# A change to a kernel

A Trainium2 kernel in Tile. Each change is traced through the code before it is run; then its result is given, and at the end why.

## The inputs

From the reference program:

~~~python
D_MODEL = 1024
BATCH = 1
SEQ = 512
DEPTH = 1
DEC_BATCH = 8
DEC_SEQ = 4
PAST_LEN = 4096
PAGE_SIZE = 128
N_RET_HEADS = 4
RET_HEAD_DIM = 256
D_RET = N_RET_HEADS * RET_HEAD_DIM
CHUNK = 128
D_CONV = D_MODEL
CONV_WIDTH = 31
N_MEM = 256
N_XA_HEADS = 4
XA_HEAD_DIM = 256
D_XA = N_XA_HEADS * XA_HEAD_DIM
N_BRANCH = 3
D_FF = 4 * D_MODEL
ROPE_BASE = 10000.0
EPS = 1e-6
D_IN = 4 * D_RET + 2 * D_CONV + D_XA + N_BRANCH * D_MODEL
SPLITS = (D_RET, 2 * D_RET, 3 * D_RET, 4 * D_RET, 4 * D_RET + 2 * D_CONV, 4 * D_RET + 2 * D_CONV + D_XA)
kernel_name = "gated_retention_conformer_memory_decoder_step"
_first_inputs = setup_inputs
_narrow_inputs = setup_inputs
~~~

The reference program's inputs, by name, type and shape:

~~~text
x_prompt: float32 [1, 512, 1024]
x_sample: float32 [8, 4, 1024]
mem_prompt: float32 [1, 256, 1024]
state_ret: float32 [1, 8, 4, 256, 256]
state_conv: float32 [1, 8, 30, 1024]
cache_mem_k: float32 [1, 8, 256, 4, 256]
cache_mem_v: float32 [1, 8, 256, 4, 256]
g_mix: float32 [1, 1024]
w_in: float32 [1, 1024, 10240]
ret_gn_g: float32 [1, 1024]
conv_w: float32 [1, 31, 1024]
conv_b: float32 [1, 1024]
conv_ln_g: float32 [1, 1024]
conv_ln_b: float32 [1, 1024]
w_conv_out: float32 [1, 1024, 1024]
w_out: float32 [1, 1024, 1024]
g_ffn: float32 [1, 1024]
w_up: float32 [1, 1024, 4096]
w_down: float32 [1, 4096, 1024]
g_mem: float32 [1, 1024]
w_mem_kv: float32 [1, 1024, 2048]
g_final: float32 [1024]
~~~

## The kernel

This version passes the check below. Parts that the changes do not touch are left out, as marked.

~~~python
from contextlib import ExitStack
import numpy as np
import concourse.bacc as bacc
import concourse.bass as bass
import concourse.tile as tile
from concourse import mybir
from concourse.bass_utils import run_bass_kernel_spmd
from concourse.masks import make_identity
F32 = mybir.dt.float32
F32R = mybir.dt.float32r
AF = mybir.ActivationFunctionType
ALU = mybir.AluOpType
AX = mybir.AxisListType
P = 128
D = 1024
NC8 = 8
SEQ = 512
NB = 8
NS = 4
TS = NB * NS
T = SEQ + TS
HALF = T // 2
NH = 4
NM = 256
CW = 31
EXT = CW - 1
XS = EXT + NS
NFF = 32
EPS = 1e-6
SCALE = 1.0 / 16.0
TAIL = EXT + NB * XS
SC_OFF = (0, 512, 896, 1152)
SC_W = 1280
VEC = {n: 8 * i for i, n in enumerate(
    ["g_mix", "gn", "conv_b", "ln_g", "ln_b", "g_ffn", "g_mem", "g_final"])}
NVEC = 64 + 8 * CW
C_KDEC = 0
C_GQ = 16
C_PAR = 20
C_G4 = 22
NCC = 26
GLU_AT = [2, 4, 8, 14, 20, 26, 33, 40]
NT = 7
WARM = 12
MARGIN = 1200
UPD3 = 1
SLOT = dict(m1=1, m2=3, m3=2, m4=7, m5=4, m6=5, m7=6)
ORDER = (1, 0, 3, 2)
PE_NS = dict(xa1=(4500, 3), xa2=(1100, 3), xa3=(4500, 3), xa4=(220, 1), ret_k=(1100, 3), ret_scores=(3200, 4),
             ret_intra_s=(850, 1), ret_v=(1100, 3), ret_o=(5600, 3), ret_state=(2600, 1), ret_back=(1100, 3),
             ret_upd=(430, 2), ln_mean=(900, 2), ln_var=(900, 2), ffn_scale=(900, 2), final=(900, 1))
def _free(ap):
    n = 1
    for s in ap.shape[1:]:
        n *= s
    return n
class Builder:
    def __init__(self, ctx, tc, a, o):
        self.tc, self.nc, self.a, self.o = tc, tc.nc, a, o
        self.sb = ctx.enter_context(tc.tile_pool(name="sb", bufs=1))
        self.phase = tc.tile_pool(name="mix", bufs=1)
        self.mx = self.phase.__enter__()
        self.ps = ctx.enter_context(tc.tile_pool(name="ps", bufs=1, space=bass.MemoryType.PSUM))
        self.posts = {}
        self.loaded = {}
        self.taps = []
        self.later = []
        self.dve_ns = 0.0
        self.pe_ns = 0.0
        self.uid = 0
        self.quota = 99
        self.nt = NT
        self.second = False
    def second_phase(self):
        self.phase.__exit__(None, None, None)
        self.phase = self.tc.tile_pool(name="ffn", bufs=1, reuse_waits="tile")
        self.mx = self.phase.__enter__()
        self.nt = 4
        self.second = True
    def name(self, s):
        self.uid += 1
        return f"{s}_{self.uid}"
    def big(self, s, shape, dt=F32):
        return self.sb.tile(shape, dt, name=self.name(s), tag="B", bufs=7)
    def tmp(self, s, n=T, dt=F32):
        return self.mx.tile([P, n], dt, name=self.name(s), tag="T", bufs=self.nt)
    def small(self, s, dt=F32):
        return self.mx.tile([P, 2 * P], dt, name=self.name(s), tag="U", bufs=3)
    def const(self, s, shape, dt=F32):
        pool = self.sb if s in ("vecs", "epsc", "ident", "ones") else self.mx
        return pool.tile(shape, dt, name=s, tag=s)
    def bank(self, s):
        return self.ps.tile([P, 512], F32, name=self.name(s), tag="ax", bufs=4)
    def v(self, fn, out, *args, **kw):
        n = _free(out)
        self.dve_ns += 75 + n * {"tensor_scalar": 0.55, "reciprocal": 6.3}.get(fn, 1.05)
        return getattr(self.nc.vector, fn)(out, *args, **kw)
    def tt(self, out, x, y, op):
        self.v("tensor_tensor", out, x, y, op=op)
    def stt(self, out, x, s, y, op0, op1):
        self.v("scalar_tensor_tensor", out, x, s, y, op0=op0, op1=op1)
    def act(self, out, x, f, **kw):
        self.nc.scalar.activation(out, x, f, **kw)
    def split(self, hi, lo, src):
        self.nc.scalar.copy(hi, src)
        yield
        self.tt(lo, src, hi, ALU.subtract)
    def tap(self):
        self.quota -= 1
        self.taps.pop(0)[1]()
    def run(self, jobs, end=None):
        def lazy(j):
            g = j()
            if g is not None:
                yield from g
        gens = [lazy(j) for j in jobs]
        while gens:
# ... lines 118 to 124 left out
    def mm3(self, out, wh, wl, xh, xl, start, stop):
        mm = self.nc.tensor.matmul
        mm(out, wh, xh, start=start, stop=False)
        mm(out, wh, xl, start=False, stop=False)
        mm(out, wl, xh, start=False, stop=stop)
    def vec(self, n, j):
        return self.vecs[:, VEC[n] + j: VEC[n] + j + 1]
    def post(self, t, fn, ns=0, banks=1):
        self.posts.setdefault(t, []).append((fn, ns, banks))
    @staticmethod
    def two(ap):
        return ap.rearrange("p (a b) -> p a b", a=2)
    def load(self, t):
# ... lines 138 to 142 left out
        if self.second:
            self.loaded[t] = []
            for k in ks:
                raw = self.mx.tile([P, 4, P], F32, name=self.name("raw"), tag="rawh", bufs=4)
# ... lines 147 to 153 left out
        elif w == "w_mem_kv" and idx % 6 > 1:
            if idx % 2 == 0:
                self.pair = self.mx.tile([P, 2, 2, 4, P], F32, name=self.name("raws"), tag="S8", bufs=2)
            raw = self.pair[:, idx % 2]
        else:
            raw = self.mx.tile([P, 2, 4, P], F32, name=self.name("raw"), tag="raw", bufs=2)
        self.nc.sync.dma_start(out=raw[:, :len(ks)], in_=src[:, ks[0]:ks[-1] + 1])
        self.loaded[t] = [raw[:, i] for i in range(len(ks))]
    def prep(self, t):
# ... lines 163 to 166 left out
        for raw in raws:
            hi = self.sb.tile([P, 4, P], F32R, name=self.name("whi"), tag="whi", bufs=4)
            lo = self.sb.tile([P, 4, P], F32R, name=self.name("wlo"), tag="wlo", bufs=4)
# ... lines 170 to 172 left out
        for raw, (hi, lo) in zip(raws, parts):
            yield
            self.tt(lo, raw, hi, ALU.subtract)
    def pe_cost(self, t):
        c = self.chunks[t]
        return len(c["hs"]) * len(c["ks"]) * 12 * (115 if c["n"] > 256 else 109)
    def up_rhs(self, h, k, s):
        return self.hs[k % 4][:, h, 2 * (k // 4) + s]
    def group_rhs(self, g):
        a = self.ag[g]
        return lambda h, k, s: a[:, h, k, s * HALF:(s + 1) * HALF]
    def pair_step(self, t):
# ... lines 185 to 188 left out
        def product(n, out, start):
            wh, wl = wts[n]
            for i in range(4):
                for w, h in ((wh, 0), (wh, 1), (wl, 0)):
                    mm(out, w[:, i], xs[i][:, h, SLOT[n]], start=(start and i == 0 and w is wh and h == 0),
                       stop=(i == 3 and w is wl), skip_group_check=True)
        s12, s3 = self.tmp("s12"), self.tmp("s3", HALF)
        s1, s2 = s12[:, :HALF], s12[:, HALF:]
        put = c["put"]
        product("m1", p, True)
        self.nc.scalar.copy(s1, p)
        self.units(1)
        product("m6", q, True)
        self.tt(s2, q, s1, ALU.add)
        self.units(1)
        product("m5", r, True)
        self.units(1)
        self.run([lambda: self.prep(t + 2), lambda: self.prep(t + 3)])
        self.load_to(t + 6)
        self.units(1)
        product("m7", q, False)
        self.tt(s3, q, s1, ALU.add)
        put(3, r, s3)
        self.units(1)
        product("m2", p, False)
        put(0, p, None)
        self.units(1)
        product("m4", q, False)
        put(2, q, s1)
        low = c["evac"](1)
        self.units(1)
        product("m3", r, False)
        put(1, r, s2)
        low()
# ... lines 223 to 226 left out
    def load_to(self, t):
        while self.loads <= t:
            self.load(self.loads)
            self.loads += 1
    def units(self, n):
        for _ in range(n):
            next(self.wgen, None)
    def quarter(self, u, i):
        if u < 16:
            t = self.mx.tile([P, 4, P], F32, name=self.name("rq"), tag="rq%d" % i, bufs=1)
            src = self.a["w_up"][2 * u + i // 2].rearrange("p (s k) c -> p s k c", s=2)[:, i % 2]
        else:
            t = self.mx.tile([P, 4, P], F32, name=self.name("rq"), tag="rq%d" % (i % 4), bufs=1)
            src = self.a["w_down"][24 + i][:, 4:8]
        self.nc.sync.dma_start(out=t, in_=src)
        self.rq[(u, i)] = t
    def high(self, src):
        hi = self.mx.tile([P, 4, P], F32R, name=self.name("sh"), tag="sh", bufs=8)
        lo = self.mx.tile([P, 4, P], F32R, name=self.name("sl"), tag="sl", bufs=8)
        self.nc.scalar.copy(hi, src)
        return src, hi, lo
    def low(self, s):
        src, hi, lo = s
        self.tt(lo, src, hi, ALU.subtract)
        return hi, lo
    def weights(self):
        for u in range(2, 16):
            a11, a12, a21, a22 = [self.rq[(u, i)] for i in range(4)]
            s3, s2 = [self.mx.tile([P, 4, P], F32, name=self.name("s"), tag="ss", bufs=2) for _ in range(2)]
            w = self.wp[u] = {}
            m1 = self.high(a11)
            self.tt(s3, a11, a21, ALU.subtract)
            yield
            self.tt(s2, a22, s3, ALU.subtract)
            yield
            m6 = self.high(s2)
            w["m1"] = self.low(m1)
            self.quarter(u + 1, 0)
            yield
            self.tt(a21, a21, a22, ALU.add)
            yield
            m5 = self.high(a21)
            w["m6"] = self.low(m6)
            yield
            m7 = self.high(s3)
            w["m5"] = self.low(m5)
            self.quarter(u + 1, 2)
            yield
            m2 = self.high(a12)
            w["m7"] = self.low(m7)
            yield
            m4 = self.high(a22)
            w["m2"] = self.low(m2)
            yield
            self.tt(a12, a12, s2, ALU.subtract)
            yield
            m3 = self.high(a12)
            w["m4"] = self.low(m4)
            self.quarter(u + 1, 3)
            yield
            w["m3"] = self.low(m3)
            self.quarter(u + 1, 1)
            yield
        held = None
# ... lines 291 to 298 left out
    def residue(self, i, r):
        self.res[i] = self.low(r)
        if i < 4:
            self.quarter(16, 4 + i)
    def step(self, t):
# ... lines 304 to 308 left out
        pt = self.ps.tile([P, 2, 512], F32, name=self.name("pp"), tag="pp", bufs=2)
# ... lines 310 to 314 left out
        for k in range(nk):
            w = [parts[k // 4][i][:, k % 4] for i in range(2)]
            for i, h in ((0, 0), (0, 1), (1, 0)):
                for s in c["hs"]:
                    mm(pt[:, s, :n], w[i], x(h, k, s), start=(k == 0 and i == h),
                       stop=(k == nk - 1 and i == 1))
# ... lines 321 to 359 left out
    def flush(self, c):
        while self.taps and self.taps[0][0] <= c:
            self.taps.pop(0)[1]()
    def evac_mem(self, j):
        def f(pt):
            t = self.tmp("mkv", NM)
            self.nc.scalar.copy(t, pt[:, 0, :NM])
            self.store(self.o["mkv"][j], t)
            if j < 8:
                yield from self.split(self.mk[:, 0, j], self.mk[:, 1, j], pt[:, 0, :NM])
            else:
                self.post(self.index[("mem", j)] + 1, lambda: self.mv_transpose(j - 8, t), 250)
        return f
    def mv_transpose(self, j, t):
        b = self.bank("mvt")
        for nb in range(2):
            self.nc.tensor.transpose(b[:, nb * P:(nb + 1) * P], t[:, nb * P:(nb + 1) * P], self.ident)
        sl = slice(j * P, (j + 1) * P)
        return lambda: self.split(self.mv[:, 0, :, sl], self.mv[:, 1, :, sl], self.two(b[:, :2 * P]))
    def evac_qx(self, h, c):
        def f(pt):
            if h == 0 and c == 0:
                xw = self.big("xw", [P, 4 * T + 4 * SEQ], F32R)
                self.qx = xw[:, :4 * T].rearrange("p (s c t) -> p s c t", s=2, c=2)
                self.pT = xw[:, 4 * T:].rearrange("p (s c t) -> p s c t", s=2, c=2)
            src = pt[:, :, :HALF]
            self.sparse_q(c, pt[:, 1, HALF - TS:HALF])
            yield from self.split(self.two(self.qx[:, 0, c]), self.two(self.qx[:, 1, c]), src)
        return f
    def sparse_q(self, c, src, eng=None):
        s = src.rearrange("p (g w i) -> p g w i", w=2, i=NS)
        d = self.qsp[:, c].rearrange("p w (g r) -> p w g r", r=32)
        for w in range(2):
            self.nc.scalar.copy(d[:, w, :, NS * w:NS * w + NS], s[:, :, w])
    @staticmethod
    def valid(ap):
        return ap.rearrange("p (g r) -> p g r", r=32)[:, :, :2 * NS]
    @staticmethod
    def pack8(ap):
        return ap.rearrange("p (g r) -> p g r", r=2 * NS)
    def load_s8(self, src, key):
        t = self.mx.tile([P, 4, 2, 256], F32, name=self.name("s8"), tag="S8", bufs=2)
        self.nc.sync.dma_start(out=t, in_=src)
        self.s8[key] = t
    def xa1(self, h):
# ... lines 405 to 418 left out
        def tail():
            for w in range(2):
                self.load_s8(self.a["cmv"][h, w], ("v", w))
            mx = self.mx.tile([P, 6], F32, name=self.name("mx"), tag="mx", bufs=1)
            nm = self.mx.tile([P, 6], F32, name=self.name("nm"), tag="nm", bufs=1)
            sm = self.mx.tile([P, 6], F32, name=self.name("sm"), tag="sm", bufs=1)
            rs = self.mx.tile([P, 6], F32, name=self.name("rs"), tag="rs", bufs=1)
            self.dve_ns += 1400
            for b in range(2):
                self.nc.vector.reduce_max(mx[:, 2 * b:2 * b + 2], self.two(sc[b]), axis=AX.X)
            self.nc.vector.reduce_max(mx[:, 4:5], sc[2][:, :NM], axis=AX.X)
            self.v("tensor_scalar", nm[:, :5], mx[:, :5], -SCALE, None, op0=ALU.mult)
            p4 = self.mx.tile([P, 4, NM], F32, name=self.name("p"), tag="P5")
            ps = self.mx.tile([P, NM], F32, name=self.name("psm"), tag="OS")
            self.p = [p4[:, i] for i in range(4)] + [ps]
            for lb in range(5):
                self.act(self.p[lb], sc[lb // 2][:, (lb % 2) * NM:(lb % 2) * NM + NM], AF.Exp,
                         bias=nm[:, lb:lb + 1], scale=SCALE, accum_out=sm[:, lb:lb + 1])
            yield
            yield
            yield
            self.v("reciprocal", rs[:, :5], sm[:, :5])
            for lb in range(5):
                self.act(self.p[lb], self.p[lb], AF.Copy, scale=rs[:, lb:lb + 1])
# ... lines 443 to 451 left out
        def tail():
            for nb in range(2):
                self.nc.scalar.copy(self.pT[:, 0, nb], tp[nb])
            for nb in range(2):
                yield
                self.tt(self.pT[:, 1, nb], tp[nb], self.pT[:, 0, nb], ALU.subtract)
            for nb in range(2):
                s = tp[2][:, nb * P:(nb + 1) * P].rearrange("p (g r) -> p g r", r=32)
                d = self.pm[:, nb].rearrange("p w (g r) -> p w g r", r=32)
                for w in range(2):
                    self.nc.scalar.copy(d[:, w, :, NS * w:NS * w + NS], s[:, :, NS * w:NS * w + NS])
        return tail
    def xa3(self, h):
# ... lines 465 to 477 left out
        def tail():
            for w in range(2):
                if h < 3:
                    self.load_s8(self.a["cmk"][h + 1, w], ("k", w))
                else:
                    self.load_s8(self.a["st"][0, w], ("s", w))
            for c in range(2):
                self.nc.scalar.copy(self.m[:, 2 * h + c, :SEQ], ob[c])
            self.os = self.mx.tile([P, 256], F32, name=self.name("os"), tag="OS")
            self.nc.scalar.copy(self.os, ob[2][:, :256])
        return tail
    def xa4(self, h):
        b = self.sample_back()
        def tail():
            for c in range(2):
                self.nc.scalar.copy(self.pack8(self.m[:, 2 * h + c, SEQ:]), self.valid(b[:, c * P:(c + 1) * P]))
        return tail
    def sample_back(self):
        b = self.bank("sb")
        for c in range(2):
            self.nc.tensor.transpose(b[:, c * P:(c + 1) * P], self.os[:, c * P:(c + 1) * P], self.ident)
        return b
    def evac_gate2(self, j):
        def f(pt):
            s = self.tmp("sg")
            self.act(self.two(s), pt[:, :, :HALF], AF.Sigmoid)
            yield
            self.tt(self.m[:, j], self.m[:, j], s, ALU.mult)
        return f
    def evac_a(self, c):
        def f(pt):
            self.abuf = self.tmp("a")
            self.nc.scalar.copy(self.two(self.abuf), pt[:, :, :HALF])
        return f
    def evac_gt(self, c):
        def f(pt):
# ... lines 514 to 517 left out
            e = self.mx.tile([P, EXT + SEQ + NB * XS], F32, name=self.name("ext"), tag="ext", bufs=2)
# ... lines 519 to 528 left out
    def queue_conv(self, c, e, es):
# ... lines 530 to 534 left out
        def tap(w):
            d = odd if w % 2 else y
            self.stt(d, e[:, w:w + SEQ], self.vecs[:, w0 + w:w0 + w + 1], d, ALU.mult, ALU.add)
        def join():
            self.tt(y, y, odd, ALU.add)
        def sample():
            cwb = self.vecs[:, w0:w0 + CW].unsqueeze(1).to_broadcast([P, NB, CW])
            r = self.mx.tile([P, NS, NB], F32, name=self.name("cr"), tag="cr", bufs=1)
            for i in range(0, NS, 2):
                pr = self.tmp("pr", 2 * NB * CW).rearrange("p (i b w) -> p i b w", i=2, b=NB)
                for d in range(2):
                    self.tt(pr[:, d], es[:, :, i + d:i + d + CW], cwb, ALU.mult)
                self.dve_ns += 580
                self.nc.vector.reduce_sum(r[:, i:i + 2], pr, axis=AX.X)
            self.v("tensor_scalar", self.y[:, c, SEQ:].rearrange("p (b i) -> p i b", i=NS), r,
                   self.vec("conv_b", c), None, op0=ALU.add)
        def total():
            if c == 0:
                self.ysum = self.mx.tile([P, T], F32, name="ysum", tag="ysum")
                self.v("tensor_copy", self.ysum, self.y[:, 0])
            else:
                self.tt(self.ysum, self.ysum, self.y[:, c], ALU.add)
# ... lines 557 to 590 left out
    def evac_v(self, h, c):
        def f(pt):
            t = self.tmp("vf")
            self.nc.scalar.copy(self.two(t), pt[:, :, :HALF])
            self.vf[c] = t
            if c == 0:
                self.vcat = self.small("vcat", F32R).rearrange("p (c s) -> p c s", c=2)
            lo = self.spread(self.vcat[:, c], t[:, SEQ:])
            yield
            self.tt(lo[:, :, 1], t[:, SEQ:].rearrange("p (b i) -> p b i", i=NS), lo[:, :, 0], ALU.subtract)
        return f
    def spread(self, dst, src):
        d = dst.rearrange("p (b w i) -> p b w i", w=4, i=NS)
        s = src.rearrange("p (b i) -> p b i", i=NS)
        self.nc.scalar.copy(d, s.unsqueeze(2).to_broadcast([P, NB, 4, NS]))
        return d
    def stack_k(self, src):
        self.kdup = self.small("kdup").rearrange("p (c s) -> p c s", c=2)
        self.kcat = self.small("kcat", F32R).rearrange("p (c s) -> p c s", c=2)
        t = self.mx.tile([P, 2, TS], F32, name=self.name("ks"), tag="ks", bufs=1)
        for c in range(2):
            self.tt(t[:, c], src[c], self.dec[:, SEQ + P:], ALU.mult)
        lo = [self.spread(self.kcat[:, c], t[:, c]) for c in range(2)]
        for c in range(2):
            self.spread(self.kdup[:, c], src[c])
        yield
        for c in range(2):
            self.tt(lo[c][:, :, 2], t[:, c].rearrange("p (b i) -> p b i", i=NS), lo[c][:, :, 0], ALU.subtract)
    def evac_g(self, c):
        def f(pt):
            s = self.tmp("sgm")
            self.act(self.two(s), pt[:, :, :HALF], AF.Sigmoid)
            yield
            self.w[c] = self.tmp("w")
            self.tt(self.two(self.w[c]), pt[:, :, :HALF], self.two(s), ALU.mult)
        return f
    def evac_gate0(self, c):
        def f(pt):
            s = self.tmp("sgm")
            self.act(self.two(s), pt[:, :, :HALF], AF.Sigmoid)
            yield
            self.tt(self.w[c], self.w[c], s, ALU.mult)
        return f
    def to_tokens(self, full, sp):
        b = [self.bank("tk") for _ in range(3)]
        for blk in range(4):
            for d in range(2):
                self.nc.tensor.transpose(b[blk // 2][:, (blk % 2) * 256 + d * P:(blk % 2) * 256 + (d + 1) * P],
                                         full[d][:, blk * P:(blk + 1) * P], self.ident)
        for d in range(2):
            self.nc.tensor.transpose(b[2][:, d * P:(d + 1) * P], sp[:, d].bitcast(F32), self.ident)
        return b
    def ret_k(self, h):
        b = self.to_tokens(self.kf, self.kcat)
        def tail():
            self.tm = self.big("tm", [P, 4, 4, 256], F32R)
            srcs = [b[i // 2][:, (i % 2) * 256:(i % 2) * 256 + 256] for i in range(4)]
            kds = [self.cc[:, C_KDEC + 4 * h + i:C_KDEC + 4 * h + i + 1] for i in range(4)]
            for i in range(4):
                self.act(self.tm[:, 0, i], srcs[i], AF.Copy, scale=kds[i])
            self.kst = self.mx.tile([P, 2, 256], F32R, name=self.name("kst"), tag="pk")
            for w in range(2):
                self.act(self.kst[:, w], b[2][:, :256], AF.Copy, scale=self.cc[:, C_PAR + w:C_PAR + w + 1])
            for i in range(4):
                yield
                self.stt(self.tm[:, 1, i], srcs[i], kds[i], self.tm[:, 0, i], ALU.mult, ALU.subtract)
        return tail
    def ret_scores(self, h):
# ... lines 659 to 665 left out
        def tail():
            self.sc = self.big("sc", [P, 2, SC_W], F32R)
            for pair in ((0, 1), (2, 3)):
                ts = []
                for jb in pair:
                    n, o = SEQ - jb * P, SC_OFF[jb]
                    t = self.tmp("scd")[:, :n]
                    self.tt(t, b[jb][:, :n], self.dec[:, :n], ALU.mult)
                    self.nc.scalar.copy(self.sc[:, 0, o:o + n], t)
                    ts.append((t, o, n))
                    yield
                for t, o, n in ts:
                    self.tt(self.sc[:, 1, o:o + n], t, self.sc[:, 0, o:o + n], ALU.subtract)
                    yield
        return tail
    def ret_v(self, h):
        b = self.to_tokens(self.vf, self.vcat)
        def tail():
            for i in range(2):
                self.nc.scalar.copy(self.tm[:, 2, 2 * i:2 * i + 2], self.two(b[i]))
            self.nc.scalar.copy(self.vst, b[2][:, :256])
            for i in range(2):
                yield
                self.tt(self.tm[:, 3, 2 * i:2 * i + 2], self.two(b[i]), self.tm[:, 2, 2 * i:2 * i + 2], ALU.subtract)
        return tail
    def ret_intra_s(self, h):
        b = self.bank("is")
        mm = self.nc.tensor.matmul
        for c in range(2):
            for w in range(2):
                mm(b[:, :P], self.kdup[:, c], self.qsp[:, c, w], start=(c == 0 and w == 0), stop=(c == 1 and w == 1))
        def tail():
            self.scs = self.mx.tile([P, P], F32, name=self.name("scs"), tag="scs")
            self.tt(self.scs, b[:, :P], self.dec[:, SEQ:SEQ + P], ALU.mult)
        return tail
    def ret_o(self, h):
# ... lines 702 to 716 left out
        def tail():
            self.on = self.mx.tile([P, 4, 256], F32, name=self.name("on"), tag="P5")
            self.os = self.mx.tile([P, 256], F32, name=self.name("os"), tag="OS")
            st = self.mx.tile([P, 5, 6], F32, name=self.name("st"), tag="st", bufs=1)
            mv = self.mx.tile([P, 5, 2], F32, name=self.name("mv"), tag="mv", bufs=1)
            rs = self.mx.tile([P, 5], F32, name=self.name("rsg"), tag="rsg", bufs=1)
            self.nc.scalar.activation(self.os, out, AF.Copy, scale=self.cc[:, C_GQ + h:C_GQ + h + 1])
            srcs = [b[i // 2][:, (i % 2) * 256:(i % 2) * 256 + 256] for i in range(4)] + [self.os]
            self.dve_ns += 5 * 500
            for i in range(5):
                self.nc.vector.bn_stats(st[:, i], srcs[i])
            for i in range(5):
                self.nc.vector.bn_aggr(mv[:, i], st[:, i])
            self.act(rs, mv[:, :, 1], AF.Sqrt, bias=self.epsc)
            yield
            yield
            self.v("reciprocal", rs, rs)
            nb = self.mx.tile([P, 5], F32, name=self.name("nb"), tag="nbg", bufs=1)
            self.stt(nb, mv[:, :, 0], -1.0, rs, ALU.mult, ALU.mult)
            for i in range(5):
                dst = self.on[:, i] if i < 4 else self.os
                self.act(dst, srcs[i], AF.Identity, scale=rs[:, i:i + 1], bias=nb[:, i:i + 1])
        return tail
    def ret_state(self, h):
        b = self.bank("rst")
        for c in range(2):
            for jb in range(4):
                k = [self.tm[:, s, jb, c * P:(c + 1) * P] for s in range(2)]
                self.mm3(b[:, c * 256:(c + 1) * 256], k[0], k[1], self.tm[:, 2, jb], self.tm[:, 3, jb],
                         jb == 0, jb == 3)
        def tail():
            t = self.tmp("stp", 512)
            self.nc.scalar.copy(t, b)
            self.store(self.o["stp"][h], t)
        return tail
# ... lines 752 to 757 left out
        def tail():
            for c in range(2):
                j = 2 * h + c
                gn = self.vec("gn", j)
                t = self.tmp("rm")
                self.stt(t[:, :SEQ], b[c], gn, self.w[c][:, :SEQ], ALU.mult, ALU.mult)
                self.stt(self.pack8(t[:, SEQ:]), self.valid(bs[:, c * P:(c + 1) * P]), gn,
                         self.pack8(self.w[c][:, SEQ:]), ALU.mult, ALU.mult)
                yield
                self.tt(self.m[:, j], self.m[:, j], t, ALU.add)
        return tail
    def ret_upd(self, h, w, gs):
        b = {g: self.bank("up") for g in gs}
        for c in range(2):
            for g in gs:
# ... lines 773 to 775 left out
        def tail():
            s8 = self.s8[("s", w)]
            g4 = self.cc[:, C_G4 + h:C_G4 + h + 1]
            for g in gs:
                self.stt(s8[:, g], s8[:, g], g4, self.two(b[g]), ALU.mult, ALU.add)
                yield
            self.store(self.o["sts"][h, w][:, gs[0]:gs[-1] + 1], s8[:, gs[0]:gs[-1] + 1])
        return tail
    def evac_gate1(self, j):
        def f(pt):
            if j == 0:
                self.g1 = self.big("g1", [P, NC8, T])
            self.act(self.two(self.g1[:, j]), pt[:, :, :HALF], AF.Sigmoid)
        return f
    def mean_of(self, src):
        b = [self.bank("mean") for _ in range(2)]
        for s in range(2):
            self.nc.tensor.matmul(b[s][:, :HALF], self.ones, src[:, s * HALF:(s + 1) * HALF], start=True, stop=True)
        return b
    def pipeline(self, key, n, stages):
        for i in range(n + max(d for d, _ in stages)):
            for d, f in stages:
                if 0 <= i - d < n:
                    self.taps.append((key, lambda f=f, c=i - d: f(c)))
    def ln_mean(self):
        self.flush(49)
        b = self.mean_of(self.ysum)
        def tail():
            mean = self.tmp("mean")
            for s in range(2):
                self.nc.scalar.copy(mean[:, s * HALF:(s + 1) * HALF], b[s][:, :HALF])
            self.vsum = self.mx.tile([P, T], F32, name="vsum", tag="ysum")
            sqs = {}
            def sub(c):
                self.tt(self.y[:, c], self.y[:, c], mean, ALU.subtract)
                sqs[c] = self.vsum if c == 0 else self.tmp("sq")
                self.act(sqs[c], self.y[:, c], AF.Square)
            def add(c):
                self.tt(self.vsum, self.vsum, sqs[c], ALU.add)
            self.pipeline(50, NC8, [(0, sub), (2, lambda c: add(c) if c else None)])
        return tail
    def ln_var(self):
        self.flush(50)
        b = self.mean_of(self.vsum)
        def tail():
            r = self.tmp("lnr")
            for s in range(2):
                self.act(r[:, s * HALF:(s + 1) * HALF], b[s][:, :HALF], AF.Sqrt, bias=self.epsc)
            self.v("reciprocal", r, r)
            self.yh = self.big("yh", [P, NC8, T], F32R)
            self.yl = self.big("yl", [P, NC8, T], F32R)
            zs = {}
            def scale(c):
                self.stt(self.y[:, c], self.y[:, c], self.vec("ln_g", c), r, ALU.mult, ALU.mult)
                zs[c] = self.tmp("zs")
                self.act(zs[c], self.y[:, c], AF.Sigmoid, bias=self.vec("ln_b", c))
            def silu(c):
                z = self.y[:, c]
                self.stt(z, z, self.vec("ln_b", c), zs[c], ALU.add, ALU.mult)
                self.nc.scalar.copy(self.yh[:, c], z)
            def low(c):
                self.tt(self.yl[:, c], self.y[:, c], self.yh[:, c], ALU.subtract)
            self.pipeline(51, NC8, [(0, scale), (1, silu), (2, low)])
        return tail
    def conv_rhs(self):
        self.flush(51)
        return self.yh, self.yl
    def evac_conv_out(self, j):
        def f(pt):
            if j == 0:
                self.mh = self.big("mh", [P, NC8, T], F32R)
                self.ml = self.big("ml", [P, NC8, T], F32R)
            t = self.tmp("co")
            self.tt(self.two(t), pt[:, :, :HALF], self.two(self.g1[:, j]), ALU.mult)
            self.tt(t, t, self.m[:, j], ALU.add)
            yield from self.split(self.mh[:, j], self.ml[:, j], t)
        return f
    def evac_out(self, j):
        def f(pt):
            i, par = j // 2, j % 2
            if j == 0:
                self.x1 = self.big("x1", [P, NC8, T])
                self.ssq = self.mx.tile([P, T], F32, name="ssq", tag="ssq")
            if par == 0:
                self.hs.append(self.big("hs", [P, 2, 8, HALF], F32R))
                self.z = self.mx.tile([P, 4, HALF], F32, name=self.name("z"), tag="Z", bufs=2)
            h = self.hs[i][:, :, 2 * par:2 * par + 2]
            x = self.two(self.x1[:, j])
            self.tt(x, pt[:, :, :HALF], self.two(self.xin[j]), ALU.add)
            gf = self.vec("g_ffn", j)
            self.act(h[:, 0], x, AF.Copy, scale=gf)
            sq = self.ssq if j == 0 else self.tmp("sq")
            self.act(sq, self.x1[:, j], AF.Square)
            self.act(self.z[:, 2 * par:2 * par + 2], x, AF.Copy, scale=gf)
            yield
            self.stt(h[:, 1], x, gf, h[:, 0], ALU.mult, ALU.subtract)
            if j:
                self.tt(self.ssq, self.ssq, sq, ALU.add)
            if par:
                z = self.z
                d = self.mx.tile([P, 4, HALF], F32, name=self.name("d"), tag="Z", bufs=2)
                self.tt(d[:, 0], z[:, 0], z[:, 1], ALU.subtract)
                self.tt(d[:, 2], z[:, 2], z[:, 0], ALU.subtract)
                self.tt(d[:, 1], z[:, 2], d[:, 0], ALU.subtract)
                self.tt(d[:, 3], z[:, 3], d[:, 1], ALU.subtract)
                yield
                yield from self.split(self.hs[i][:, 0, 4:], self.hs[i][:, 1, 4:], d)
        return f
    def ffn_scale(self):
        b = self.mean_of(self.ssq)
        def tail():
            self.v2 = self.tmp("v2")
            for s in range(2):
                self.act(self.v2[:, s * HALF:(s + 1) * HALF], b[s][:, :HALF], AF.Identity, bias=self.epsc)
            self.rs2 = self.mx.tile([P, T], F32, name="rs2", tag="rs2")
            self.nc.scalar.copy(self.rs2, self.v2)
            self.act(self.mx.tile([P, 1], F32, name="warm", tag="warm"), self.epsc, AF.Sqrt)
        return tail
    def scale_x(self, j):
        def tail():
            self.tt(self.x1[:, j], self.x1[:, j], self.v2, ALU.mult)
        return tail
    def invert(self):
        def tail():
            self.v("reciprocal", self.rs2, self.rs2)
        return tail
    def act_tile(self, g):
        if g not in self.ag:
            self.ag[g] = self.big("a", [P, 2, 4, T], F32R)
        return self.ag[g]
    def evac_up(self, k):
        def f(pt):
            a = self.act_tile(0)
            r = self.tmp("r")
            self.act(self.two(r), pt[:, :, :HALF], AF.Relu)
            self.act(r, r, AF.Square)
            yield from self.split(a[:, 0, k], a[:, 1, k], r)
        return f
    def put_pair(self, u):
        def put(i, src, add):
            if i == 3:
                self.z = self.mx.tile([P, 4, HALF], F32, name=self.name("z"), tag="Z", bufs=2)
            d = self.z[:, ORDER[i]]
            if add is None:
                self.act(d, src, AF.Relu)
            else:
                self.tt(d, src, add, ALU.add)
        return put
    def evac_pair(self, u):
        def f(par):
            z, a = self.z[:, 2 * par:2 * par + 2], self.act_tile(u // 2)
            k = 2 * (u % 2) + par
            self.act(z if par else z[:, 0], z if par else z[:, 0], AF.Relu)
            self.act(z, z, AF.Square)
            if u > 13:
                self.tt(z, z, self.two(self.rs2), ALU.mult)
            self.nc.scalar.copy(self.two(a[:, 0, k]), z)
            def low():
                self.tt(self.two(a[:, 1, k]), z, self.two(a[:, 0, k]), ALU.subtract)
            return low
        return f
    def evac_down(self, g, j):
        def f(pt):
            x = self.two(self.x1[:, j])
            self.tt(x, pt[:, :, :HALF], x, ALU.add)
            if g == 6:
                self.tt(self.x1[:, j], self.x1[:, j], self.rs2, ALU.mult)
        return f
    def evac_last(self, s, j):
        def f(pt):
# ... lines 946 to 950 left out
            if j == 0:
                if s == 0:
                    self.fsqt = self.mx.tile([P, T], F32, name="fsq", tag="ssq")
                self.fsq[s] = self.fsqt[:, sl]
            sq = self.tmp("sq", HALF) if j else self.fsq[s]
            self.act(sq, x, AF.Square)
            self.fsq7[s] = sq
        return f
    def final(self, s):
# ... lines 960 to 962 left out
        def tail():
            sl = slice(s * HALF, (s + 1) * HALF)
            r = self.tmp("fr", HALF)
            self.act(r, b[:, :HALF], AF.Sqrt, bias=self.epsc)
            pieces = (3, 1)[s]
            def recip(i):
                h = r[:, HALF * i // pieces:HALF * (i + 1) // pieces]
                self.v("reciprocal", h, h)
            def item(j):
                x = self.x1[:, j, sl]
                self.stt(x, x, self.vec("g_final", j), r, ALU.mult, ALU.mult)
                if s == 1 and j > 5:
                    self.nc.sync.dma_start(out=self.o["y"][s][:, j], in_=self.x1[:, j, sl])
                elif j % 2:
                    self.nc.sync.dma_start(out=self.o["y"][s][:, j - 1:j + 1], in_=self.x1[:, j - 1:j + 1, sl])
            self.taps += [(70 + s, lambda i=i: recip(i)) for i in range(pieces)]
            self.taps += [(70 + s, lambda j=j: item(j)) for j in range(NC8)]
        return tail
    def store(self, dst, src):
        self.post_now_store.append((dst, src))
    def cur(self, key):
        return self.index[key]
    def build(self):
        nc = self.nc
# ... lines 987 to 990 left out
        memt = self.mx.tile([P, 2, D], F32, name="memt", tag="S8", bufs=2)
# ... lines 992 to 1001 left out
        for i, k in enumerate(mix):
# ... lines 1003 to 1005 left out
            seq.append(k)
        seq += [("g1", j) for j in range(8)] + [("co", j) for j in range(8)] + [("wo", j) for j in range(8)]
        seq += [("up", k) for k in range(4)]
        for u in range(2, 16):
            seq += [("pair", u)] + [("dn", u // 2 - 1, 4 * (u % 2) + j) for j in range(4)]
        seq += [("last", s, j) for s in range(2) for j in range(8)]
        self.index = {k: i for i, k in enumerate(seq)}
        ix = self.index
        hx = lambda: (self.hh, self.hl)
        self.chunks = []
        for k in seq:
            n = k[0]
            d = dict(ahead=4, hs=(0, 1), ks=(0, 1), n=HALF, rhs=hx)
            if n == "mem":
                d.update(w=("w_mem_kv", k[1]), ahead=6, hs=(0,), n=NM, rhs=lambda: (self.memh, self.meml),
                         evac=self.evac_mem(k[1]))
            elif n == "qx":
# ... lines 1023 to 1029 left out
            elif n in ("k", "q"):
                d.update(w=("w_in", (8 if n == "k" else 0) + 2 * k[1] + k[2]), evac=self.evac_rope(n, k[1], k[2]))
            elif n == "v":
                d.update(w=("w_in", 16 + 2 * k[1] + k[2]), evac=self.evac_v(k[1], k[2]))
# ... lines 1034 to 1039 left out
            elif n == "co":
                d.update(w=("w_conv_out", k[1]), rhs=self.conv_rhs, evac=self.evac_conv_out(k[1]))
            elif n == "wo":
                d.update(w=("w_out", k[1]), rhs=lambda: (self.mh, self.ml), evac=self.evac_out(k[1]))
            elif n == "up":
                d.update(w=("w_up", k[1]), late=k[1] == 0, rhs=lambda: self.up_rhs, evac=self.evac_up(k[1]), units=3)
            elif n == "pair":
                d.update(products=lambda u=k[1]: self.wp.pop(u), slots=lambda: self.hs, put=self.put_pair(k[1]),
                         evac=self.evac_pair(k[1]))
            elif n == "dn":
                g = k[1]
                d.update(w=("w_down", 8 * (g // 2) + k[2]), ks=(g % 2,), rhs=lambda g=g: self.group_rhs(g),
                         evac=self.evac_down(g, k[2]), units=1)
            else:
                d.update(quota=1, ks=(1,), hs=(k[1],), rhs=lambda: self.group_rhs(7),
                         evac=self.evac_last(k[1], k[2]), parts=lambda j=k[2]: [self.res[j]])
            if n in ("up", "pair", "dn", "last"):
                d.update(ffn=True, ahead=4 if n == "up" else 0)
            self.chunks.append(d)
        for s in range(2):
# ... lines 1060 to 1065 left out
        xs = self.mx.tile([TS, D], F32, name="xs", tag="P5")
        def x_load(i):
            if i < 4:
                nc.sync.dma_start(out=xt[:, i], in_=self.a["xp"][i * P:(i + 1) * P])
            else:
                nc.sync.dma_start(out=xs, in_=self.a["xs"])
        self.epsc = self.const("epsc", [P, 1])
# ... lines 1073 to 1079 left out
        self.pm = self.mx.tile([P, 2, 2, P], F32, name="pm", tag="pk")
        for t in (self.qsp, self.pm):
            nc.gpsimd.memset(t, 0.0)
        rstd = self.mx.tile([P, 7], F32, name="rstd", tag="rstd")
# ... lines 1084 to 1086 left out
        def square(x, i):
            p = x.shape[0]
            self.act(self.mx.tile([P, D], F32, name=self.name("sqd"), tag="ext", bufs=2)[:p], x, AF.Square,
                     accum_out=rstd[:p, i:i + 1])
        def normalise(xs, i):
            r = rstd[:, i:i + len(xs)]
            self.act(r, r, AF.Sqrt, scale=1.0 / D, bias=self.epsc)
            yield
            self.v("reciprocal", r, r)
            for n, x in enumerate(xs):
                yield
                self.v("tensor_scalar", x, x, r[:x.shape[0], n:n + 1], None, op0=ALU.mult)
# ... lines 1099 to 1109 left out
        def mem_split(g):
            b = mb[g]
            for k in range(2):
                gm, src = self.vec("g_mem", 2 * g + k), b[:, k * NM:(k + 1) * NM]
                self.act(self.memh[:, 2 * g + k], src, AF.Copy, scale=gm)
                yield
                self.stt(self.meml[:, 2 * g + k], src, gm, self.memh[:, 2 * g + k], ALU.mult, ALU.subtract)
        self.run([lambda: self.prep(0), lambda: mem_split(0), lambda: mem_split(1)])
        self.run([lambda: mem_split(2), lambda: mem_split(3), lambda: self.prep(1)])
# ... lines 1119 to 1122 left out
        def x_square(i):
            square(xt[:, i] if i < 4 else xs, 2 + i)
        def x_transpose(k):
            b = self.bank("xt")
            for s in range(4):
                nc.tensor.transpose(b[:, s * P:(s + 1) * P], xt[:, s, k * P:(k + 1) * P], self.ident)
            def tail():
                if k == 0:
                    self.hh = self.big("hh", [P, NC8, T], F32R)
                    self.hl = self.big("hl", [P, NC8, T], F32R)
                gm = self.vec("g_mix", k)
                self.act(self.hh[:, k, :SEQ], b, AF.Copy, scale=gm)
                yield
                self.stt(self.hl[:, k, :SEQ], b, gm, self.hh[:, k, :SEQ], ALU.mult, ALU.subtract)
            return tail
        def xs_transpose():
            b = self.bank("xst")
            for k in range(NC8):
                nc.tensor.transpose(b[:, k * TS:(k + 1) * TS], xs[:, k * P:(k + 1) * P], self.ident[:TS, :TS])
            def tail():
                g = self.vecs[:, VEC["g_mix"]:VEC["g_mix"] + 8].unsqueeze(2).to_broadcast([P, NC8, TS])
                t = self.tmp("xsg", NC8 * TS).rearrange("p (k t) -> p k t", k=NC8)
                self.tt(t, b[:, :NC8 * TS].rearrange("p (k t) -> p k t", k=NC8), g, ALU.mult)
                yield from self.split(self.hh[:, :, SEQ:], self.hl[:, :, SEQ:], t)
            return tail
        for i in range(5):
            self.post((0, 1, 3, 4, 5)[i], lambda i=i: (lambda: x_load(i)))
            self.post((3, 4, 5, 6, 7)[i], lambda i=i: (lambda: x_square(i)))
        self.post(5, lambda: (lambda: normalise([xt[:, 0], xt[:, 1]], 2)))
        self.post(8, lambda: (lambda: normalise([xt[:, 2], xt[:, 3], xs], 4)))
        for k in range(NC8):
            self.post(max(9, 8 + k), lambda k=k: x_transpose(k), 450)
        self.post(10, xs_transpose, 250)
        def consts():
            def tail():
                self.m = self.big("m", [P, NC8, T])
                self.y = self.big("y", [P, NC8, T])
                for w in range(2):
                    self.load_s8(self.a["cmk"][0, w], ("k", w))
                self.cs = self.const("cossin", [P, 2, T])
                nc.sync.dma_start(out=self.cs, in_=self.a["cs"])
            return tail
        self.post(ix[("mem", 15)], consts)
        def at(key, d, fn, *args):
            self.post(ix[key] + d, lambda: fn(*args), *PE_NS.get(fn.__name__, (0, 0)))
        for h in range(NH):
            at(("qx", h, 1), 1, self.xa1, h)
            at(("qx", h, 1), 3, self.xa2, h)
            at(("qx", h, 1), 4, self.xa3, h)
            at(("qx", h, 1), 5, self.xa4, h)
            assert ix[("g2", 2 * h)] > ix[("qx", h, 1)] + 5
            if h < 3:
                assert ix[("qx", h + 1, 1)] + 1 > ix[("qx", h, 1)] + 4
        def dec_load(h):
            def tail():
                self.dec = self.mx.tile([P, SEQ + P + TS], F32, name=self.name("dec"), tag="dec")
                nc.sync.dma_start(out=self.dec, in_=self.a["dec"][h])
            return tail
        for h in range(NH):
            at(("k", h, 0), 0, dec_load, h)
            at(("k", h, 1), 3, self.ret_k, h)
            at(("q", h, 1), 2, self.ret_scores, h)
            at(("v", h, 1), 1, self.ret_intra_s, h)
            at(("v", h, 1), 2, self.ret_v, h)
            at(("v", h, 1), 3, self.ret_o, h)
            at(("g0", h, 1), 0, self.ret_state, h)
            at(("g0", h, 1), 1, self.ret_back, h)
            for i in range(4):
                k, d = (("g0", h, 1), (2, 3, 4, 4)[i]) if h < 3 else (("co", 0), UPD3 + i)
                at(k, d, self.ret_upd, h, i // 2, (2 * (i % 2), 2 * (i % 2) + 1))
            if h < 3:
                for w in range(2):
                    at(("g0", h, 1), 5 + 2 * w, self.load_s8, self.a["st"][h + 1, w], ("s", w))
        at(("g", 3, 0), 0, self.ln_mean)
        at(("g1", 1), 0, self.ln_var)
        self.fsq, self.fsq7 = {}, {}
        at(("last", 1, 0), 0, self.final, 0)
        self.xin = {}
        def xin_load(j):
            def tail():
                self.xin[j] = self.tmp("xin")
                nc.sync.dma_start(out=self.xin[j], in_=self.a["xT"][:, j])
            return tail
        self.loads = ix[("pair", 2)]
        self.hs, self.ag, self.rq, self.wp, self.res = [], {}, {}, {}, {}
        self.wgen = self.weights()
        for j in range(2, 8):
            at(("wo", j), -2, xin_load, j)
        at(("wo", 7), 1, self.ffn_scale)
        for i in range(4):
            at(("wo", 3 + i), 0, lambda i=i: (lambda: self.quarter(2, i)))
        for j in range(8):
            at(("up", 1 + j // 3), 0, self.scale_x, j)
        at(("pair", 4), 0, self.invert)
        pending = []
        for t in range(len(self.chunks)):
            if t == ix[("wo", 0)]:
                self.second_phase()
                for j in range(2):
                    xin_load(j)()
            self.step(t)
            for dst, src in pending:
                nc.sync.dma_start(out=dst, in_=src)
            pending = self.post_now_store
            self.post_now_store = []
        self.run([self.final(1)])
        self.flush(99)
        self.phase.__exit__(None, None, None)
def _constants():
    f = np.float32
    inv = np.power(10000.0, -np.arange(0, 256, 2, dtype=f).astype(np.float64) / 256).astype(f)
    pos = np.concatenate([np.arange(SEQ), np.tile(4096 + np.arange(NS), NB)]).astype(f)
    ang = (pos[None, :] * inv[:, None]).astype(np.float64)
    cs = np.stack([np.cos(ang), np.sin(ang)], axis=1).astype(f)
    gam = 1.0 - np.exp2(-5.0 - np.arange(NH, dtype=np.float64))
    j = np.arange(P)
    diff = np.arange(SEQ)[None, :] - j[:, None]
    dec = np.where(diff >= 0, gam[:, None, None] ** np.maximum(diff, 0)[None], 0.0) * SCALE
    s = np.arange(P)
    ok, b, i = (s % 32) < 8, 2 * (s // 32) + (s % 32) // 4, s % 4
    b2, part = s // 16, (s % 16) // 4
    same = (part < 2)[:, None] & ok[None, :] & (b2[:, None] == b[None, :]) & (i[:, None] <= i[None, :])
    msk = np.where(same[None], gam[:, None, None] ** (-(i[None, :, None] + 1.0)), 0.0) * SCALE
    kds = gam[:, None, None] ** (3.0 - np.tile(np.arange(NS), NB)[None, None, :]) * SCALE + np.zeros((1, P, 1))
    cc = np.zeros((P, NCC))
    for h in range(NH):
        for blk in range(4):
            cc[:, C_KDEC + 4 * h + blk] = gam[h] ** (511 - (P * blk + j)) * SCALE
        cc[:, C_GQ + h] = gam[h] ** (i + 1.0)
        for w in range(2):
# ... lines 1253 to 1255 left out
def _tiles(w):
    k, n = w.shape
    return w.reshape(k // D, NC8, P, n // P, P).transpose(0, 3, 2, 1, 4).reshape(-1, P, NC8, P)
def _rows(x):
    return x.reshape(x.shape[0], NC8, P).transpose(2, 1, 0)
def kernel(**inputs):
# ... lines 1262 to 1285 left out
    a = {k: nc.dram_tensor("in_" + k, v.shape, F32, kind="ExternalInput").ap() for k, v in ins.items()}
    o = {k: nc.dram_tensor("out_" + k, s, F32, kind="ExternalOutput").ap() for k, s in outs.items()}
# ... lines 1288 to 1297 left out
    tail = r["cs"].reshape(D, TAIL)
# ... lines 1299 to 1304 left out
~~~

## The check

Each version is built for the chip and then run in the instruction-level simulator with its race detector on. The run must end, and the outputs must be finite and agree with the reference within bounds. A version can fail by a data race, a semaphore race, a deadlock, NaN or inf, wrong values, a read of memory that it has not written, or a refusal by the build. The simulator fills memory that was never written with NaN and refuses most reads of bytes that still belong to an earlier tile. Tile gives a tile its slot at its first write; tiles of one tag take their slots in the order in which the code first writes them, while other ready work may be reordered; a deadlock over slots is found when the kernel is built. The race detector takes semaphore waits and drains, with what follows from them, as order. Queue order serves between TensorE's matmuls and transposes, except in the row-tile case below; on another engine it does not order a compute instruction's write after an earlier compute instruction's read, whatever the distance. It also counts as data races, when nothing orders them, two engines on one PSUM bank and 32-partition quadrant, reads included; two matmuls from different row tiles of one tiling mode into one bank and quadrant; and two Pool instructions in which different Q7 cores both read or both write the same 16 partitions, the cores being counted from each operand's start partition. A wait on an engine's compute instruction covers its earlier compute instructions. Most reads of SBUF or PSUM bytes last written under another tensor's name are refused, padding included.

## Change 1, to the kernel above

~~~diff
--- before.py
+++ after.py
@@ -44,7 +44,7 @@
 WARM = 12
 MARGIN = 1200
 UPD3 = 1
-SLOT = dict(m1=1, m2=3, m3=2, m4=7, m5=4, m6=5, m7=6)
+SLOT = dict(m1=1, m2=3, m3=2, m4=7, m5=5, m6=6, m7=4)
 ORDER = (1, 0, 3, 2)
 PE_NS = dict(xa1=(4500, 3), xa2=(1100, 3), xa3=(4500, 3), xa4=(220, 1), ret_k=(1100, 3), ret_scores=(3200, 4),
              ret_intra_s=(850, 1), ret_v=(1100, 3), ret_o=(5600, 3), ret_state=(2600, 1), ret_back=(1100, 3),
@@ -872,15 +872,17 @@
             if j:
                 self.tt(self.ssq, self.ssq, sq, ALU.add)
             if par:
-                z = self.z
-                d = self.mx.tile([P, 4, HALF], F32, name=self.name("d"), tag="Z", bufs=2)
-                self.tt(d[:, 0], z[:, 0], z[:, 1], ALU.subtract)
-                self.tt(d[:, 2], z[:, 2], z[:, 0], ALU.subtract)
-                self.tt(d[:, 1], z[:, 2], d[:, 0], ALU.subtract)
-                self.tt(d[:, 3], z[:, 3], d[:, 1], ALU.subtract)
-                yield
-                yield from self.split(self.hs[i][:, 0, 4:], self.hs[i][:, 1, 4:], d)
-        return f
+                self.post(self.index[("wo", j + 1) if j < 7 else ("up", 1)], lambda z=self.z: self.sums(i, z))
+        return f
+    def sums(self, i, z):
+        def tail():
+            self.tt(z[:, 1], z[:, 0], z[:, 1], ALU.subtract)
+            self.tt(z[:, 0], z[:, 2], z[:, 0], ALU.subtract)
+            self.tt(z[:, 2], z[:, 2], z[:, 1], ALU.subtract)
+            self.tt(z[:, 3], z[:, 3], z[:, 2], ALU.subtract)
+            yield
+            yield from self.split(self.hs[i][:, 0, 4:], self.hs[i][:, 1, 4:], z)
+        return tail
     def ffn_scale(self):
         b = self.mean_of(self.ssq)
         def tail():
@@ -895,9 +897,10 @@
         def tail():
             self.tt(self.x1[:, j], self.x1[:, j], self.v2, ALU.mult)
         return tail
-    def invert(self):
-        def tail():
-            self.v("reciprocal", self.rs2, self.rs2)
+    def invert(self, i):
+        def tail():
+            r = self.rs2[:, 68 * i:68 * i + 68]
+            self.v("reciprocal", r, r)
         return tail
     def act_tile(self, g):
         if g not in self.ag:
@@ -1213,7 +1216,8 @@
             at(("wo", 3 + i), 0, lambda i=i: (lambda: self.quarter(2, i)))
         for j in range(8):
             at(("up", 1 + j // 3), 0, self.scale_x, j)
-        at(("pair", 4), 0, self.invert)
+        for i in range(8):
+            at(("dn", 3, i), 0, self.invert, i)
         pending = []
         for t in range(len(self.chunks)):
             if t == ix[("wo", 0)]:
~~~

### Trace

**Step 1. The diff, hunk by hunk.**
- `SLOT`: m5 goes from 4 to 5, m6 from 5 to 6, m7 from 6 to 4. This is the index into dim 2 of the `hs` tiles that `product` streams as rhs.
- `evac_out`: the `d` tile (tag "Z") and its four subtracts and split go. An odd `j` instead posts a job at `("wo", j+1)`, or at `("up", 1)` for j = 7, with `z` bound by default argument.
- `sums`: new; four DVE subtracts in place on `z`, then a split into `hs[i][:, 0, 4:]` and `hs[i][:, 1, 4:]`.
- `invert(i)`: reciprocal of 68 columns of `rs2`.
- `build`: eight posts at `("dn", 3, i)` replace the one at `("pair", 4)`.

**Step 2. Do slots and sums still agree?** Write z0..z3 for the values before any subtract.
- Old: d0 = z0−z1, d2 = z2−z0, d1 = z2−d0, d3 = z3−d1. Slots 4..7 held d0, d1, d2, d3, so m5 read d0, m6 read d1, m7 read d2 and m4 read d3.
- New, in code order: `z[:, 1]` becomes z0−z1 = d0. `z[:, 0]` becomes z2−z0 = d2, and z0 is still original there. `z[:, 2]` becomes z2−d0 = d1. `z[:, 3]` becomes z3−d1 = d3.
- Slots 4..7 now hold d2, d0, d1, d3. The table reads m7=4 (d2), m5=5 (d0), m6=6 (d1), m4=7 (d3). Every product gets its old operand, with the same rounding. m1, m2 and m3 read slots 1, 3 and 2, which are untouched, and `up_rhs` reads `2 * (k // 4) + s`, at most 3.

**Step 3. Are the in-place subtracts ordered?** Op 1 reads z0; op 2 writes z0 with no true dependency on op 1. Op 3 writes z2, which op 2 read, while its true dependency is on op 1 only. Queue order does not order a DVE write after an earlier read for the detector. The scheduler records write-after-read dependencies from tile accesses. The kernel already has the same shape: in `weights`, `w["m2"] = self.low(m2)` reads a12 on DVE, and `self.tt(a12, a12, s2, ALU.subtract)` later overwrites it, s2 being older. Op 1's output is exactly its second input, element on element; `tensor_tensor` has no two-port mode (the Trainium skill, VectorE: DVE Perf Modes), so the split-half hazard of overlapping operands does not arise. All inputs start at partition 0, so start quadrants match.

**Step 4. Who writes z before `sums`?** For i = 0, j = 0 creates the tile and ACT writes `z[:, 0:2]`; j = 1 writes `z[:, 2:4]`, then after the yield posts the job with that same `self.z`. All four slices exist under that name. `i` is local to that call of `f`, so a later chunk cannot rebind it. `f` still contains a yield and stays a generator.

**Step 5. Can a post made inside an evacuation come too late?** The targets are: j = 1 to wo 2, j = 3 to wo 4, j = 5 to wo 6, j = 7 to up 1 (two steps on). `evac_mem` posts from inside its body at `self.index[("mem", j)] + 1`, so a next-step target is picked up when posted from an evacuation. The new post comes after a `yield`, later in the generator. Lines 118 to 124 of `run` and 321 to 359 of `step` are left out; the printed `while gens:` suggests that generators are exhausted before `run` returns. No printed line shows a job lost.

**Step 6. Z slots: could two buffers deadlock?**
- wo 0 takes the first slot for z(0), wo 2 the second for z(1).
- `sums(0)` is posted at wo 2; z(2) is first written in the evacuation of wo 4, two steps later.
- `sums(1)` at wo 4 precedes z(3) at wo 6. `sums(2)` at wo 6 and `sums(3)` at up 1 precede the first `put_pair` tile, at pair 2 after up 3.
- Every last reader of the displaced tile is therefore written before the new tile's first write. Only a deferral of two whole steps would turn this round; the post has ns = 0, and the deferral lines are left out. Dropping `d` lowers the demand on the tag.

**Step 7. Are slots 4..7 of `hs` written before the pair steps read them?** `hs[3]` is last, at up 1. First reader: `xs[i][:, h, SLOT[n]]` in `pair_step` for u = 2, after up 1, up 2 and up 3. The up chunks read slots 0..3 only. m1 of pair 2 needs slot 1; slots 4..7 come later still. The bytes belong to the same `hs` tile, so no other tile's data is met.

**Step 8. Does `rs2` get inverted whole, and in time?** 8 × 68 = 544 = `T` = 512 + 32, so slices 0:68 up to 476:544 cover it exactly once. `("dn", u // 2 - 1, 4 * (u % 2) + j)` gives dn 3 for u = 8 (i = 0..3) and u = 9 (i = 4..7), so all eight keys exist. Consumers: `if u > 13` in `evac_pair`, and `if g == 6` in `evac_down` (u = 14, 15). Pairs 10 to 13 lie between the last slice and the first reader. The producer, `ffn_scale`, is posted at `("wo", 7)` + 1, long before. `scale_x` uses `v2`, which is never inverted.

**Step 9. Are posts served on dn steps?** `scale_x` runs on up chunks and `final(0)` on `("last", 1, 0)`; both are `ffn=True` chunks without `products`, like dn. `at` looks up "invert" in `PE_NS` and gets (0, 0). The tail returns None, which `lazy` accepts. The reciprocal is in place, fp32 in SBUF, with a 68-column operand of legal alignment.

**Step 10. Removed block and neighbours.** The old split was ordered inside wo 7; its readers depend on `hs` accesses, so the edges move with the writes. No PSUM bank changes hands: `sums` and `invert` call no `bank`.

**Step 11. Weighing.** No fault was met. The riskiest new access is the in-place write of `z[:, 0]` and `z[:, 2]` right after DVE reads of them, closed by the tracked write-after-read edge that `self.tt(a12, a12, s2, ALU.subtract)` already relies on; the permuted result is closed by the new `SLOT` line. What remains uncertain is the unseen handling of posts. The forecast is that the version passes.

Verdict before the run: it passes the check (chance of passing: 86 in 100).

### Result

The version passed the check.

## Why change 1 passed

A near version deadlocked:

~~~text
DeadlockException: Deadlock detected!
Tile d_1165_8822 (needed by I-8823, InstTensorTensor from kernel.py::97) is waiting for a slot of tag 'Z' of pool 'ffn' (bufs=2); all of that tag's slots are held by z_1143_8674, z_1162_8814.
If the tiles on a line above must be live at the same time, raise bufs= for their tag or give some of them another tag.
  line 1293, in kernel: with tile.TileContext(nc) as tc, ExitStack() as ctx:
~~~

From that version to this one:

~~~diff
--- before.py
+++ after.py
@@ -45,5 +45,5 @@
 MARGIN = 1200
 UPD3 = 1
-SLOT = dict(m1=1, m2=3, m3=2, m4=7, m5=4, m6=5, m7=6)
+SLOT = dict(m1=1, m2=3, m3=2, m4=7, m5=5, m6=6, m7=4)
 ORDER = (1, 0, 3, 2)
 PE_NS = dict(xa1=(4500, 3), xa2=(1100, 3), xa3=(4500, 3), xa4=(220, 1), ret_k=(1100, 3), ret_scores=(3200, 4),
@@ -877,11 +877,10 @@
     def sums(self, i, z):
         def tail():
-            d = self.mx.tile([P, 4, HALF], F32, name=self.name("d"), tag="Z", bufs=2)
-            self.tt(d[:, 0], z[:, 0], z[:, 1], ALU.subtract)
-            self.tt(d[:, 2], z[:, 2], z[:, 0], ALU.subtract)
-            self.tt(d[:, 1], z[:, 2], d[:, 0], ALU.subtract)
-            self.tt(d[:, 3], z[:, 3], d[:, 1], ALU.subtract)
-            yield
-            yield from self.split(self.hs[i][:, 0, 4:], self.hs[i][:, 1, 4:], d)
+            self.tt(z[:, 1], z[:, 0], z[:, 1], ALU.subtract)
+            self.tt(z[:, 0], z[:, 2], z[:, 0], ALU.subtract)
+            self.tt(z[:, 2], z[:, 2], z[:, 1], ALU.subtract)
+            self.tt(z[:, 3], z[:, 3], z[:, 2], ALU.subtract)
+            yield
+            yield from self.split(self.hs[i][:, 0, 4:], self.hs[i][:, 1, 4:], z)
         return tail
     def ffn_scale(self):
~~~

The easiest place to break was tag "Z", which has `bufs=2`. Moving the sums to a post one step later lets the next `z` be written first. An even `j` allocates `z`, the next `j` posts `sums(i, z)` at `("wo", j + 1)`, and that step's evacuation takes the second slot.

The near version then needed a third slot for `d`: `d_1165_8822` waits while `z_1143_8674` and `z_1162_8814` hold both. They are likely z(0) and z(1). z(0) cannot be released, because the waiting `InstTensorTensor` and its successors read it. z(1) is released only after `sums(1)`, which comes later.

Here `sums` allocates nothing: `self.tt(z[:, 1], z[:, 0], z[:, 1], ALU.subtract)` and the next three lines work inside `z`. Two slots suffice, since for i = 0 and 1 `sums(i)` is posted at wo 2i+2 and z(i+2) is first written at wo 2i+4, while `sums(2)` at wo 6 and `sums(3)` at up 1 come before the first `put_pair` tile at pair 2. In the kernel before the change, `d` was written in the same evacuation as the odd `j`, before the next `z`.

In-place order leaves d2, d0, d1, d3 in slots 4 to 7, which `m5=5, m6=6, m7=4` follows. The deciding rule, from the message and the stated slot order: a tile waits at its first write for a slot whose holders must be finished.

The trace in hindsight. The forecast was right. Step 6 decided it: `sums(0)` is posted at wo 2 and z(2) comes at wo 4, so two slots suffice without `d`. Step 2's slot permutation and Step 8's 8 × 68 = 544 recount correctly.

Step 10 is false in "The old split was ordered inside wo 7": it ran at wo 1, 3, 5 and 7, once for each `i`.

Step 5 rested on the left-out lines of `run` and `step`; Step 6 on the unseen deferral. The pass settles, for this build, that the posts are served and that the race detector reports none of the in-place reads and writes. Step 11 ranked that write-after-read order riskiest; the near run shows the slot count was the tighter place. A chip run: not run.

To carry over. When work that reads a pooled tile is postponed past the first write of the tag's next tile, count the live tiles at that later point, including any the postponed work allocates. If it is then done in place, check which slot each result ends in against the index table.
